# A change to a kernel

A Trainium2 kernel in raw Bass. Each change is traced through the code before it is run; then its result is given, and at the end why.

## The inputs

From the reference program:

~~~python
D_MODEL = 1024
BATCH = 1
SEQ = 256
DEPTH = 2
CHUNK = 64
Q_BLOCK = 128
D_MIX = D_MODEL
D_FF = 2816
CONV_K = 4
EPS = 1e-6
ROPE_THETA = 10000.0
GDN_HEADS = 4
GDN_DK = 64
GDN_DV = 64
GDN_QK_W = GDN_HEADS * GDN_DK
GDN_W = GDN_HEADS * GDN_DV
DIFF_HEADS = 4
DIFF_DH = 32
DIFF_DV = 2 * DIFF_DH
DIFF_QK_W = 2 * DIFF_HEADS * DIFF_DH
DIFF_W = DIFF_HEADS * DIFF_DV
SSD_HEADS = 4
SSD_P = 64
SSD_N = 128
SSD_G = 2
SSD_W = SSD_HEADS * SSD_P
MLSTM_HEADS = 4
MLSTM_DH = 64
MLSTM_W = MLSTM_HEADS * MLSTM_DH
IN_SPLITS = (GDN_QK_W, GDN_QK_W, GDN_W, GDN_W, GDN_HEADS, GDN_HEADS,
             DIFF_QK_W, DIFF_QK_W, DIFF_W,
             SSD_W, SSD_W + 2 * SSD_G * SSD_N, SSD_HEADS,
             MLSTM_W, MLSTM_W, MLSTM_W, MLSTM_W, MLSTM_HEADS, MLSTM_HEADS)
IN_COLS = sum(IN_SPLITS)
_first_inputs = first_inputs
_narrow_inputs = first_inputs
HEAD_DIM = 64
RET_HEADS = 4
RET_DK = 64
RET_DV = 128
DIL_HEADS = 4
SB_HEADS = 4
IN_WIDTH = sum(IN_SIZES)
BLOCK = 128
def setup_inputs(seed=0):
    out = dict(first_inputs(seed))
    for name, value in second_inputs(seed + 1).items():
        if name != "x":
            out[name + "_2"] = value
    return out
def setup_inputs(seed=0):
    import zlib
    import numpy as np
    out = dict(_drawn_inputs(seed))
    spreads = {}
    factors = {'b_ada_2': 2.992}
    for name, (base, spread) in spreads.items():
        noise = np.random.default_rng([zlib.crc32(name.encode()), seed]).standard_normal(out[name].shape)
        drawn = base * np.exp(spread * noise) if base else spread * noise
        out[name] = jnp.asarray(drawn.astype(out[name].dtype))
    for name, factor in factors.items():
        out[name] = (out[name] * factor).astype(out[name].dtype)
    return out
~~~

## The kernel

This version passes the check below. Parts that the changes do not touch are left out, as marked.

~~~python
from contextlib import ExitStack
import numpy as np
import concourse.bass as bass
from concourse import mybir
F32 = mybir.dt.float32
F32R = mybir.dt.float32r
BF16 = mybir.dt.bfloat16
ALU = mybir.AluOpType
ACT = mybir.ActivationFunctionType
AX = mybir.AxisListType.X
P = 128
SEQ = 256
TILES = SEQ // P
D = 1024
KT = D // P
DFF = 2816
FB = 256
NF = DFF // FB
DEPTH = 2
# ... lines 20 to 24 left out
SLOTS = 4
UNIT = 1024
UBUF = 3
CREDIT = 8
# ... lines 29 to 31 left out
SMALL = 20
SMALL_AT = 2
GROUPS = 6
MODC = 3 * KT
# ... lines 36 to 45 left out
C_IDENT, C_TRIU, C_ONES, C_SU, C_BLOCK = 0, 128, 256, 384, 512
# ... lines 47 to 62 left out
        self.sem, self.names, self.turn = sem, names.split(), 0
# ... lines 64 to 74 left out
def build(nc, t, out):
    ctx = ExitStack()
    def sb(name, shape, dt=F32):
        return ctx.enter_context(nc.sbuf_tensor(name, shape, dt))
    def sem(name):
        return ctx.enter_context(nc.semaphore(name))
    def steps(name, names):
        return Steps(sem(name), names)
    ps = ctx.enter_context(nc.psum_tensor("ps", [P, 8, 512], F32))
# ... lines 84 to 86 left out
    hT_hi, hT_lo = hT[:, 0, :, :], hT[:, 1, :, :]
    raw = sb("raw", [P, SLOTS, KT * FB])
    w_hi = sb("w_hi", [P, UBUF, UNIT], F32R)
    w_lo = sb("w_lo", [P, UBUF, UNIT], F32R)
# ... lines 91 to 101 left out
    ONES, SU = base[:, C_ONES:C_ONES + P], base[:, C_SU:C_SU + P]
    TU = base[:, C_TRIU:C_TRIU + SEQ]
    x_ready = sem("x_ready")
# ... lines 105 to 107 left out
    raw_in = [sem(f"raw_in{i}") for i in range(SLOTS)]
    unit_hi, unit_lo = sem("unit_hi"), sem("unit_lo")
    unit_done = sem("unit_done")
    silu_done, act_ready = sem("silu_done"), sem("act_ready")
    gate_part, gate_sum = sem("gate_part"), sem("gate_sum")
    up_part, up_sum = sem("up_part"), sem("up_sum")
    act_split, act_rest = sem("act_split"), sem("act_rest")
    proj_evac = sem("proj_evac")
# ... lines 116 to 125 left out
    ln_a = steps("ln_a", "root")
    def settle(eng):
# ... lines 128 to 147 stand in the diff
            o, c = ps[:, bank, s * SEQ:(s + 1) * SEQ], slice(s * P, (s + 1) * P)
            for k in range(4):
                nc.tensor.matmul(o, h_[:, k, c], hT_hi[:, 4 * half + k, :], start=(half == s == k == 0), stop=False)
                nc.tensor.matmul(o, h_[:, k, c], hT_lo[:, 4 * half + k, :], start=False, stop=False)
        unit_ready(pe, unit_lo, B, j)
        for s in range(2):
            o, c = ps[:, bank, s * SEQ:(s + 1) * SEQ], slice(s * P, (s + 1) * P)
            for k in range(4):
# ... lines 156 to 162 stand in the diff
            o, c = ps[:, bank + s, :].rearrange("p (z t) -> p z t", z=2), slice(s * P, (s + 1) * P)
            for k in range(4):
                nc.tensor.matmul(o, h_[:, k, c], hT[:, :, 4 * half + k, :], start=(half == k == 0), stop=False)
        unit_ready(pe, unit_lo, B, j)
        for s in range(2):
            c = slice(s * P, (s + 1) * P)
            for k in range(4):
                last = nc.tensor.matmul(ps[:, bank + s, 0:SEQ], l_[:, k, c], hT_hi[:, 4 * half + k, :], start=False,
# ... lines 171 to 177 stand in the diff
            for s in range(2):
                for k in range(4):
                    nc.tensor.matmul(ps[:, 4 + s, z * SEQ:(z + 1) * SEQ], h_[:, k, s * P:(s + 1) * P], hT[:, z, k, :],
                                     start=(z == k == 0), stop=False)
        unit_ready(pe, unit_lo, B, 0)
        for s in range(2):
            for k in range(4):
# ... lines 185 to 191 stand in the diff
        for tile in range(TILES):
            o, c = ps[:, bank, tile * width:(tile + 1) * width], slice(tile * P, (tile + 1) * P)
            for k in range(chunks):
                nc.tensor.matmul(o, hT_hi[:, 4 * half + k, c], h_[:, k, :], start=(half == tile == k == 0), stop=False)
                nc.tensor.matmul(o, hT_lo[:, 4 * half + k, c], h_[:, k, :], start=False, stop=False)
        unit_ready(pe, unit_lo, B, j)
        for tile in range(TILES):
            o, c = ps[:, bank, tile * width:(tile + 1) * width], slice(tile * P, (tile + 1) * P)
            for k in range(chunks):
                last = nc.tensor.matmul(o, hT_hi[:, 4 * half + k, c], l_[:, k, :], start=False,
                                        stop=(end and tile == 1 and k == chunks - 1))
        last.then_inc(unit_done, 1)
    def row_pair(pe, B, j, left):
# ... lines 205 to 211 stand in the diff
                        nc.tensor.matmul(ps[:, 2 * tile + half, :], part[:, c], w_hi[:, buf, half * 512:(half + 1) * 512],
                                         start=False, stop=False)
                unit_ready(pe, unit_lo, B, j + i)
                for half in range(2):
                    last = nc.tensor.matmul(ps[:, 2 * tile + half, :], left[i][0][:, c],
                                            w_lo[:, buf, half * 512:(half + 1) * 512], start=False, stop=i == 1)
                if tile == 1:
# ... lines 219 to 225 stand in the diff
            for i, part in enumerate(left):
                for half in range(2):
                    nc.tensor.matmul(ps[:, 2 * tile + half, :], part[:, c], w_hi[:, buf, half * 512:(half + 1) * 512],
                                     start=start and i == 0, stop=False)
        unit_ready(pe, unit_lo, B, j)
        for tile in range(TILES):
            c = slice(tile * P, (tile + 1) * P)
            for half in range(2):
                last = nc.tensor.matmul(ps[:, 2 * tile + half, :], left[0][:, c],
                                        w_lo[:, buf, half * 512:(half + 1) * 512], start=False, stop=stop)
        last.then_inc(unit_done, 1)
    def ffn_load(sp, l, slot, w, i):
        sp.dma_start(raw[:, slot, :], w[bass.ds(l, 1), i, :, :].rearrange("l i p n -> p (l i n)")).then_inc(
            raw_in[slot], 16)
    def ffn_sp(sp, B, l, wg, wu, wd, extra, between=None):
        sp.wait_ge(unit_lo, B + (CREDIT - 6))
        ffn_load(sp, l, 0, wg, slice(0, 1))
        sp.wait_ge(unit_lo, B + (CREDIT - 4))
        ffn_load(sp, l, 1, wu, slice(0, 1))
        sp.wait_ge(unit_lo, B + (2 + CREDIT))
        ffn_load(sp, l, 0, wg, slice(1, 2))
        sp.wait_ge(unit_lo, B + (4 + CREDIT))
        ffn_load(sp, l, 1, wu, slice(1, 2))
        ffn_load(sp, l, 2, wd, slice(0, 1))
        extra()
        if between:
            between(first_chunk)
        for first, end in FFN_LOOPS[1:] if between else ((2, NF),):
            with sp.Fori(first, end) as i:
                sp.wait_ge(unit_lo, B + i * 6 + (CREDIT - 4))
                ffn_load(sp, l, 0, wg, bass.ds(i, 1))
                sp.wait_ge(unit_lo, B + i * 6 + (CREDIT - 2))
                ffn_load(sp, l, 1, wu, bass.ds(i, 1))
                ffn_load(sp, l, 2, wd, bass.ds(i - 1, 1))
                if between and first == 2:
                    between(i - 1)
        ffn_load(sp, l, 3, wd, slice(NF - 1, NF))
    def ffn_pe(pe, B, f, g):
        left = lambda kk: (act_hi[:, kk, :], act_lo[:, kk, :])
        def gate_up(n, j, entry=False):
            pe.wait_ge(silu_done, n + 1)
            if entry:
# ... lines 268 to 285 stand in the diff
        pe.wait_ge(act_split, f * NF + NF)
        pe.wait_ge(act_rest, f * NF + NF + 1)
        row_pair(pe, B, 6 * NF - 2, [(hT_hi[:, kk, :], hT_lo[:, kk, :]) for kk in range(2)])
    def ffn_act(a, B, loads, f):
        def split_act(n, done, home=act_hi):
            a.wait_ge(act_ready, n + 2)
            a.wait_ge(unit_done, done)
            nc.scalar.activation(home[:, 0:FB // P, :].rearrange("p s t -> p (s t)"), act, ACT.Copy).then_inc(act_split, 1)
        def gate_copy(n, done):
            a.wait_ge(unit_done, done)
            a.wait_ge(up_sum, n + 1)
# ... lines 297 to 300 left out
        def up_copy(n, done):
# ... lines 302 to 325 stand in the diff
            nc.vector.tensor_tensor(home[:, 0:FB // P, :].rearrange("p s t -> p (s t)"), act,
                                    hi[:, 0:FB // P, :].rearrange("p s t -> p (s t)").bitcast(F32),
                                    ALU.subtract).then_inc(act_rest, 1)
        def halves(z, bank):
            return z.rearrange("p (s t) -> p s t", s=2), ps[:, bank:bank + 2, 0:SEQ]
        def gate_add(n):
# ... lines 332 to 334 left out
            nc.vector.tensor_tensor(out_, in_, part, ALU.add).then_inc(gate_sum, 1)
        def product(n):
            v.wait_ge(up_part, n + 1)
            v.wait_ge(act_rest, n + 1)
            out_, in_ = halves(act, 6)
            nc.vector.tensor_tensor(out_, in_, part, ALU.add).then_inc(up_sum, 1)
            v.wait_ge(silu_done, n + 2)
# ... lines 342 to 368 stand in the diff
        for k in range(KT):
# ... lines 370 to 374 left out
    def split_hi(a, i, A):
        nc.scalar.activation(hT_half(hT_hi, i), ps[:, 4 + 2 * i:6 + 2 * i, :], ACT.Copy).then_inc(A.done(f"hi{i}"), 1)
# ... lines 377 to 401 left out
    def pre_hi(a, g):
        for name, tile, b in PIECES:
# ... lines 404 to 418 stand in the diff
                                 accum_out=stat[:, 2 + tile:3 + tile]).then_inc(pre_ra.done(f"ssq{tile}"), 1)
# ... lines 420 to 428 stand in the diff
            v.wait_ge(pre_ra.sem, pre_ra.at(f"root{tile}", g))
            nc.vector.reciprocal(stat[:, 2 + tile:3 + tile], stat[:, 2 + tile:3 + tile]).then_inc(pre_rv.done(f"rstd{tile}"), 1)
# ... lines 431 to 444 stand in the diff
        nc.vector.tensor_tensor(tok[:], x[:], over(scale1, [P, TILES, D], 1), ALU.mult).then_inc(pre2_v.done("scaled"), 1)
        v.wait_ge(pre2_v.sem, pre2_v.at("scaled", g - 6))
# ... lines 447 to 453 stand in the diff
            if tile == 0:
# ... lines 455 to 457 left out
            nc.scalar.activation(hidden[:], acc(tile), ACT.Square,
                                 accum_out=stat[:, tile:tile + 1]).then_inc(post_a.done(f"ssq{tile}"), 1)
# ... lines 460 to 462 left out
    def post_dve(v, g):
        v.wait_ge(rows_in, g * 16 + 32)
        for tile in range(TILES):
# ... lines 466 to 472 left out
            nc.vector.scalar_tensor_tensor(x[:, tile, :], tok[:, tile, :], stat[:, tile:tile + 1],
                                           x[:, tile, :], ALU.mult, ALU.add).then_inc(x_ready, 8)
# ... lines 475 to 477 left out
    def ln_dve(v, h, ready, gate):
# ... lines 479 to 497 left out
        nc.vector.tensor_scalar(stat[:, 0:2], mv[:, :, 1], LN_EPS, None, ALU.add).then_inc(ln_v.done("var"), 1)
# ... lines 499 to 508 left out
        last.then_inc(x_ready, 16)
    def mixer_load(sp, B, ends, n, src, width=KT * FB):
        sp.wait_ge(unit_lo, B + (CREDIT + (ends[n - SLOTS] if n >= SLOTS else (-6, -4, -2, 0)[n])))
        sp.dma_start(raw[:, n % SLOTS, 0:width], src).then_inc(raw_in[n % SLOTS], 16)
    def mixer_units(ends, n):
        first = ends[n - 1] if n else 0
        return [(j, j - first) for j in range(first, ends[n])]
# ... lines 516 to 532 stand in the diff
        return nc.tensor.matmul(ps[:, bank, SEQ:SEQ + P], kT_s[:, P:SEQ], qT_t[:, P:SEQ], start=True, stop=True)
# ... lines 534 to 538 left out
        return nc.tensor.matmul(out, col.to_broadcast([P, P]), IDENT, start=True, stop=True)
# ... lines 540 to 547 left out
        def take(self, *shape):
            n = int(np.prod(shape))
            piece = arena[:, self.at:self.at + n]
            self.at += n
            assert self.at <= ARENA, (self.at, ARENA)
            if len(shape) == 2:
                piece = piece.rearrange("p (a b) -> p a b", a=shape[0])
            if len(shape) == 3:
                piece = piece.rearrange("p (a b c) -> p a b c", a=shape[0], b=shape[1])
            if len(shape) == 4:
                piece = piece.rearrange("p (a b c d) -> p a b c d", a=shape[0], b=shape[1], c=shape[2])
            return piece
# ... lines 560 to 619 left out
    con_in, par_in = sem("con_in"), sem("par_in")
# ... lines 621 to 652 left out
    def mixer1_pe(pe, B, l, g):
        def after(S, name):
            pe.wait_ge(S.sem, S.at(name, l))
        def project(n):
            pe.wait_ge(proj_evac, l * IN1 + n + 3)
            for j, half in mixer_units(ENDS1, n):
# ... lines 659 to 669 stand in the diff
            for odd in range(2):
                if odd:
                    after(T1, name + "_even")
                for h in (odd, odd + 2):
                    k_, q_ = kT[head(h), h // 2, :], qT[head(h), h // 2, :]
# ... lines 675 to 879 left out
    def mixer1_act(a, B, loads, l):
# ... lines 881 to 887 left out
        def projection(n):
            mixer_hi(a, B, ENDS1, n + 1, loads)
            a.wait_ge(unit_done, B + (ENDS1[n] + CREDIT))
            bank = 6 + n % 2
# ... lines 892 to 903 left out
            last.then_inc(proj_evac, 1)
        def softmax_exp(c):
            after(V1, f"nmax_d{c}")
            for j in range(4 * c, 4 * c + 4):
                for tile, part in enumerate((slice(0, P), slice(P, 384))):
# ... lines 909 to 915 stand in the diff
        nc.scalar.activation(cv[:, 0:4, :], cv[:, 0:4, :], ACT.Silu).then_inc(A1.done("silu_qk"), 1)
# ... lines 917 to 1010 left out
    def convolve(v, after, chunks, names, between=None):
# ... lines 1012 to 1024 left out
    def mixer1_dve(v, B, l):
# ... lines 1026 to 1043 left out
            nc.vector.tensor_tensor(X[:, i % 2, z:2, :], X[:, i % 2, z:2, :], ps[:, 1 + z:3, :],
                                    ALU.subtract).then_inc(inv_x, 1)
# ... lines 1046 to 1052 stand in the diff
        v.wait_ge(proj_evac, l * IN1 + 2 + 4)
        convolve(v, after, range(0, 4), ("cq0", "cq1", "cq2", "conv_qk"), lambda k: lo(3) if k == 1 else None)
        v.wait_ge(proj_evac, l * IN1 + SMALL_AT + 1 + 4)
        nc.vector.tensor_tensor(sp_x, small[:, :, 8:SMALL], over(par[:, R_SPB:R_SPB + 12], [P, TILES, 12], 1),
                                ALU.add).then_inc(V1.done("sp_in"), 1)
# ... lines 1058 to 1063 left out
        nc.vector.tensor_scalar(sp_u, sp_e, 1.0, None, ALU.add).then_inc(V1.done("sp_u"), 1)
        after(V1, "sp_u")
        nc.vector.tensor_scalar(sp_c, sp_u, -1.0, None, ALU.add).then_inc(V1.done("sp_um"), 1)
# ... lines 1067 to 1075 left out
        nc.vector.tensor_tensor(sp_x, sp_x, sp_l, ALU.add).then_inc(V1.done("sp_l"), 1)
        after(V1, "sp_l")
        nc.vector.tensor_tensor(sp_x, sp_x, sp_e, ALU.add).then_inc(V1.done("sp"), 1)
# ... lines 1079 to 1272 left out
        def norms(i, c, gains):
            h_ = slice(c.start // 64, c.stop // 64)
# ... lines 1275 to 1301 left out
    def mixer1_pool(p, l):
# ... lines 1303 to 1307 left out
        for name, buf in (("dec_g", dT), ("dec_s", dT2), ("dec_m", dT2)):
            after(A1, name)
            mask(buf).then_inc(G1.done(name), 1)
    m2 = Arena()
    con2 = m2.take(N2)
# ... lines 1313 to 1319 stand in the diff
    m2.at = mark2
    rot_in = m2.take(TILES, 4 * SEQ)
    rot = m2.take(TILES, 4 * SEQ)
    half = m2.take(TILES, 512)
    m2.at = mark2
    b1, b2, b3 = (m2.take(H, 384) for _ in range(3))
    m2.at = mark2 + 5 * 1024
# ... lines 1327 to 1337 left out
    RET = con2[:, C2_RET:C2_RET + H * 384].rearrange("p (h n) -> p h n", h=H)
    ROT = con2[:, C2_ROT:C2_ROT + 256].rearrange("p (z t k n) -> p z t k n", z=2, t=2, k=2)
# ... lines 1340 to 1381 stand in the diff
        nc.scalar.activation(mrow[:, 0, :].rearrange(two, b=2), ps[:, 0:2, :], ACT.Copy).then_inc(mod_a.done("shift"), 1)
        a.wait_ge(mod_t, 3 * h + 2)
        nc.scalar.activation(mrow[:, 1, :].rearrange(two, b=2), ps[:, 2:4, :], ACT.Identity,
                             bias=one[:]).then_inc(mod_a.done("scale"), 1)
        a.wait_ge(mod_t, 3 * h + 3)
        nc.scalar.activation(mrow[:, 2, :].rearrange(two, b=2), ps[:, 4:6, :], ACT.Identity, scale=0.5 if half else 1.0,
                             bias=half1[:] if half else one[:]).then_inc(mod_a.done("rows"), 1)
    def mod_pe(pe, h):
        pe.wait_ge(cols_v, GROUPS if h > 4 else 5 if h > 3 else 4)
        if h:
            pe.wait_ge(ln_v.sem, ln_v.at("gated", h - 1))
        else:
            pe.wait_ge(x_ready, 6 * 16 + 16)
        for part in range(3):
# ... lines 1396 to 1398 left out
            last.then_inc(mod_t, 1)
# ... lines 1400 to 1405 left out
    def mixer2_pe(pe, B, l, g):
        def after(S, name):
            pe.wait_ge(S.sem, S.at(name, l))
        for n in range(IN2):
            pe.wait_ge(proj_evac, l * IN2 + (DEPTH * IN1 + n + 1))
# ... lines 1411 to 1417 stand in the diff
                    for tile in range(TILES):
# ... lines 1419 to 1427 left out
        pe.wait_ge(proj_evac, l * IN2 + (DEPTH * IN1 + IN2 + 4))
# ... lines 1429 to 1432 left out
        for h in range(H):
            q_, k_ = rqk[head(h), 4 + h // 2, :], rqk[head(h), 6 + h // 2, :]
# ... lines 1435 to 1473 left out
    def mixer2_act(a, B, loads, l):
        def after(S, name):
# ... lines 1476 to 1482 stand in the diff
            if n < 4:
# ... lines 1484 to 1493 left out
            last.then_inc(proj_evac, 1)
# ... lines 1495 to 1520 left out
    def mixer2_dve(v, B, l):
        def after(S, name):
            v.wait_ge(S.sem, S.at(name, l))
        def rotate_q_k(tile):
            s_ = rot_in[:, tile, :].rearrange("p (k h z n) -> p k h z n", k=2, h=8, z=2)
            d_ = rot[:, tile, :].rearrange("p (k h z n) -> p k h z n", k=2, h=8, z=2)
# ... lines 1527 to 1533 stand in the diff
                v.wait_ge(proj_evac, l * IN2 + (DEPTH * IN1 + 4 + 4))
# ... lines 1535 to 1539 left out
        nc.vector.tensor_tensor(b2, ps[:, 0:4, 0:384], over(NEGC, [P, H, 384], 1), ALU.add).then_inc(V2.done("mask_d"), 1)
# ... lines 1541 to 1593 left out
    def mixer2_pool(p, l):
        def after(S, name):
            p.wait_ge(S.sem, S.at(name, l))
        after(V2, "t_b")
        d_ = diag(b3)
        nc.gpsimd.tensor_tensor(d_, d_, over(SU, [P, H, 2, P], 1, 1), ALU.mult).then_inc(G2.done("keep"), 1)
        after(A2, "exp_b")
        d_ = diag(b4)
# ... lines 1602 to 1608 stand in the diff
    bias_in = sem("bias_in")
    one_set = sem("one_set")
    out_sent = sem("out_sent")
    def rows_load(sp, g):
        sp.dma_start(rows[:].rearrange("p a b -> p (a b)"),
                     t["rows"][bass.ds(g + 1, 1), :].to_broadcast([P, 2 * D])).then_inc(rows_in, 16)
    block = ctx.enter_context(nc.Block())
    def units1(l):
        B = l * LU1
        return B, B + FU, B + (FU + ENDS1[-1])
    def units2(l):
        B = l * LU2 + DEPTH * LU1
        return B, B + FU, B + (FU + ENDS2[-1])
    def loads(l, mix, base):
        first = [l * (2 * n + mix) + b for n, b in zip(FFN_LOADS, base)]
        return first, [a + n for a, n in zip(first, FFN_LOADS)], [a + (n + mix) for a, n in zip(first, FFN_LOADS)]
    def loads1(l):
# ... lines 1626 to 1638 stand in the diff
            sp.wait_ge(pre_v.sem, pre_v.at("tok1", g))
            rows_load(sp, g)
        def layer_rows(l):
            norm_rows(l * 3)
            sp.dma_start(par, t["par"][bass.ds(l, 1), :].to_broadcast([P, NR])).then_inc(par_in, 16)
            sp.dma_start(fp, t["fpar"][bass.ds(l, 1), :, :].rearrange("l p n -> p (l n)")).then_inc(par_in, 16)
            if l == 0:
                sp.dma_start(con, t["con1"][:, NBASE:N1]).then_inc(con_in, 16)
                sp.dma_start(bcol[:], t["b_ada"]).then_inc(bias_in, 16)
# ... lines 1648 to 1668 stand in the diff
    @block.tensor
    def _(pe):
        pe.wait_ge(base_in, 16)
        pre_pe(pe, 0)
        for l in range(DEPTH):
# ... lines 1674 to 1689 stand in the diff
            B = units2(l)
# ... lines 1691 to 1699 stand in the diff
            pre_pe(pe, g + 2)
# ... lines 1701 to 1741 stand in the diff
    @block.vector
    def _(v):
        nc.vector.memset(one[:], 1.0).then_inc(one_set, 1)
        nc.vector.memset(half1[:], 0.5).then_inc(one_set, 1)
        nc.vector.memset(eps[:, 0:1], EPS).then_inc(one_set, 1)
# ... lines 1747 to 1795 stand in the diff
    i = np.arange(P)
# ... lines 1797 to 1820 left out
    con2 = np.zeros((P, N2), f32)
# ... lines 1822 to 1840 left out
def column_tiles(w, width=FB):
# ... lines 1842 to 1847 left out
def layout(i):
    con, con2 = tables()
# ... lines 1850 to 1861 left out
    w = i["w_in_2"]
# ... lines 1863 to 1871 stand in the diff
    r1 = np.concatenate([np.concatenate([none, post_g]), np.concatenate([pre_g, none])], 1)
    r2 = np.stack([i["ln_gain_2"], i["ln_bias_2"]], 2).reshape(6, 2, D)
# ... lines 1874 to 1896 left out
~~~

## The check

Each version is built for the chip and then run in the instruction-level simulator with its race detector on. The run must end, and the outputs must be finite and agree with the reference within bounds. A version can fail by a data race, a semaphore race, a deadlock, NaN or inf, wrong values, a read of memory that it has not written, or a refusal by the build. The simulator fills memory that was never written with NaN and refuses most reads of bytes that still belong to an earlier tile.

## Change 1, to the kernel above

~~~diff
--- before.py
+++ after.py
@@ -128,20 +128,29 @@
         eng.sem_inc(settled, 1)
     def acc(tile):
         return ps[:, 2 * tile:2 * tile + 2, :]
-    def hi_unit(a, B, j, buf, slot, loads, half, width=UNIT):
+    def home(B, j):
+        return (B + (j[1] if isinstance(j, tuple) else j)) % UBUF
+    def hi_unit(a, B, j, slot, loads, half, width=UNIT):
+        buf = home(B, j)
         if half == 0:
             a.wait_ge(raw_in[slot], loads * 16)
         a.wait_ge(unit_done, B + (j - UBUF + 1 + CREDIT if not isinstance(j, tuple) else j[0] + (j[1] - UBUF + 1 + CREDIT)))
         nc.scalar.activation(w_hi[:, buf, 0:width], raw[:, slot, half * UNIT:half * UNIT + width],
                              ACT.Copy).then_inc(unit_hi, 1)
-    def lo_unit(v, B, j, buf, slot, half, width=UNIT):
+    def lo_unit(v, B, j, slot, half, width=UNIT):
+        buf = home(B, j)
         v.wait_ge(unit_hi, B + (j + 1 if not isinstance(j, tuple) else j[0] + (j[1] + 1)))
         nc.vector.tensor_tensor(w_lo[:, buf, 0:width], raw[:, slot, half * UNIT:half * UNIT + width],
                                 w_hi[:, buf, 0:width].bitcast(F32), ALU.subtract).then_inc(unit_lo, 1)
+    def first_hi(a, B, loads):
+        hi_unit(a, B, 0, 0, loads[0] + 1, 0)
+    def first_lo(v, B):
+        lo_unit(v, B, 0, 0, 0)
     def unit_ready(pe, which, B, j):
         n = 1 + (CREDIT if which is unit_lo else 0)
         pe.wait_ge(which, B + (j + n if not isinstance(j, tuple) else j[0] + (j[1] + n)))
-    def feature_unit(pe, B, j, buf, bank, half):
+    def feature_unit(pe, B, j, bank, half):
+        buf = home(B, j)
         h_, l_ = (w[:, buf, :].rearrange("p (k n) -> p k n", k=4) for w in (w_hi, w_lo))
         unit_ready(pe, unit_hi, B, j)
         for s in range(2):
@@ -156,7 +165,8 @@
                 last = nc.tensor.matmul(o, l_[:, k, c], hT_hi[:, 4 * half + k, :], start=False,
                                         stop=(half == s == 1 and k == 3))
         last.then_inc(unit_done, 1)
-    def wide_unit(pe, B, j, buf, bank, half):
+    def wide_unit(pe, B, j, bank, half):
+        buf = home(B, j)
         h_, l_ = (w[:, buf, :].rearrange("p (k n) -> p k n", k=4) for w in (w_hi, w_lo))
         unit_ready(pe, unit_hi, B, j)
         for s in range(2):
@@ -171,7 +181,7 @@
                                         stop=(half == 1 and k == 3))
         last.then_inc(unit_done, 1)
     def entry_unit(pe, B, g):
-        h_, l_ = (w[:, 0, :].rearrange("p (k n) -> p k n", k=4) for w in (w_hi, w_lo))
+        h_, l_ = (w[:, home(B, 0), :].rearrange("p (k n) -> p k n", k=4) for w in (w_hi, w_lo))
         unit_ready(pe, unit_hi, B, 0)
         for z, come in enumerate((pre_half_hi, pre_half_lo)):
             come(pe, g)
@@ -185,7 +195,8 @@
                 last = nc.tensor.matmul(ps[:, 4 + s, 0:SEQ], l_[:, k, s * P:(s + 1) * P], hT_hi[:, k, :],
                                         start=False, stop=False)
         last.then_inc(unit_done, 1)
-    def token_unit(pe, B, j, buf, bank, half, width=FB, chunks=4):
+    def token_unit(pe, B, j, bank, half, width=FB, chunks=4):
+        buf = home(B, j)
         h_, l_ = (w[:, buf, 0:chunks * width].rearrange("p (k n) -> p k n", k=chunks) for w in (w_hi, w_lo))
         end = half == 1 or chunks == KT
         unit_ready(pe, unit_hi, B, j)
@@ -205,7 +216,7 @@
         for tile in range(TILES):
             c = slice(tile * P, (tile + 1) * P)
             for i in range(2):
-                buf = (j + i) % UBUF
+                buf = home(B, j + i)
                 unit_ready(pe, unit_hi, B, j + i)
                 for part in left[i]:
                     for half in range(2):
@@ -219,7 +230,8 @@
                     last.then_inc(unit_done, 1)
             if tile == 0:
                 last.then_inc(acc_half, 1)
-    def row_unit(pe, B, j, buf, left, start, stop):
+    def row_unit(pe, B, j, left, start, stop):
+        buf = home(B, j)
         unit_ready(pe, unit_hi, B, j)
         for tile in range(TILES):
             c = slice(tile * P, (tile + 1) * P)
@@ -268,18 +280,18 @@
                 entry_unit(pe, B, g)
                 pre_done(pe, g)
             else:
-                wide_unit(pe, B, j(0), j(0)[1] % UBUF, 4, 0)
-            wide_unit(pe, B, j(1), (j(1) if not isinstance(j(1), tuple) else j(1)[1]) % UBUF, 4, 1)
+                wide_unit(pe, B, j(0), 4, 0)
+            wide_unit(pe, B, j(1), 4, 1)
             pe.wait_ge(act_ready, n + 1)
-            wide_unit(pe, B, j(2), (j(2) if not isinstance(j(2), tuple) else j(2)[1]) % UBUF, 6, 0)
-            wide_unit(pe, B, j(3), (j(3) if not isinstance(j(3), tuple) else j(3)[1]) % UBUF, 6, 1)
+            wide_unit(pe, B, j(2), 6, 0)
+            wide_unit(pe, B, j(3), 6, 1)
         gate_up(f * NF, lambda r: r, True)
         def full_round(i, start):
             gate_up(f * NF + i, lambda r: (i * 6, r - 2))
             pe.wait_ge(act_split, f * NF + i)
             pe.wait_ge(act_rest, f * NF + i + 1)
-            row_unit(pe, B, (i * 6, 2), 2, left(0), start, False)
-            row_unit(pe, B, (i * 6, 3), 0, left(1), False, False)
+            row_unit(pe, B, (i * 6, 2), left(0), start, False)
+            row_unit(pe, B, (i * 6, 3), left(1), False, False)
         full_round(1, True)
         with pe.Fori(2, NF) as i:
             full_round(i, False)
@@ -302,24 +314,24 @@
             a.wait_ge(unit_done, done)
             nc.scalar.activation(part, ps[:, 6:8, SEQ:512], ACT.Copy).then_inc(up_part, 1)
         for r in range(1, 4):
-            hi_unit(a, B, r if r >= UBUF - 1 else UBUF - 1, r % UBUF, r // 2, loads[r // 2] + 1, r % 2)
+            hi_unit(a, B, r, r // 2, loads[r // 2] + 1, r % 2)
         gate_copy(f * NF, B + (2 + CREDIT))
         silu(f * NF)
         with a.Fori(1, NF) as i:
             for r in range(2):
-                hi_unit(a, B, (i * 6, r - 2), (r - 2) % UBUF, 0, loads[0] + i + 1, r)
+                hi_unit(a, B, (i * 6, r - 2), 0, loads[0] + i + 1, r)
             up_copy(f * NF + i - 1, B + i * 6 + (CREDIT - 2))
             split_act(f * NF + i - 1, B + i * 6 + (CREDIT - 2))
             for r in range(2, 4):
-                hi_unit(a, B, (i * 6, r - 2), (r - 2) % UBUF, 1, loads[1] + i + 1, r - 2)
+                hi_unit(a, B, (i * 6, r - 2), 1, loads[1] + i + 1, r - 2)
             gate_copy(f * NF + i, B + i * 6 + CREDIT)
-            hi_unit(a, B, (i * 6, 2), 2, 2, loads[2] + i, 0)
+            hi_unit(a, B, (i * 6, 2), 2, loads[2] + i, 0)
             silu(f * NF + i)
-            hi_unit(a, B, (i * 6, 3), 0, 2, loads[2] + i, 1)
+            hi_unit(a, B, (i * 6, 3), 2, loads[2] + i, 1)
         up_copy(f * NF + (NF - 1), B + (NF * 6 - 4 + CREDIT))
-        hi_unit(a, B, 6 * NF - 2, (6 * NF - 2) % UBUF, 3, loads[3] + 1, 0)
+        hi_unit(a, B, 6 * NF - 2, 3, loads[3] + 1, 0)
         split_act(f * NF + (NF - 1), B + (NF * 6 - 4 + CREDIT), hT_hi)
-        hi_unit(a, B, 6 * NF - 1, (6 * NF - 1) % UBUF, 3, loads[3] + 1, 1)
+        hi_unit(a, B, 6 * NF - 1, 3, loads[3] + 1, 1)
     def ffn_dve(v, B, f, between=None):
         def rest_act(n, home=act_lo, hi=act_hi):
             v.wait_ge(act_split, n + 1)
@@ -342,27 +354,27 @@
             v.wait_ge(up_sum, n + 2)
             nc.vector.tensor_tensor(act, silu_g, act, ALU.mult).then_inc(act_ready, 1)
         for r in range(1, 4):
-            lo_unit(v, B, r, r % UBUF, r // 2, r % 2)
+            lo_unit(v, B, r, r // 2, r % 2)
         gate_add(f * NF)
         for first, end in FFN_LOOPS if between else ((1, NF),):
             with v.Fori(first, end) as i:
                 for r in range(2):
-                    lo_unit(v, B, (i * 6, r - 2), (r - 2) % UBUF, 0, r)
+                    lo_unit(v, B, (i * 6, r - 2), 0, r)
                 product(f * NF + i - 1)
                 rest_act(f * NF + i - 1)
                 for r in range(2, 4):
-                    lo_unit(v, B, (i * 6, r - 2), (r - 2) % UBUF, 1, r % 2)
+                    lo_unit(v, B, (i * 6, r - 2), 1, r % 2)
                 gate_add(f * NF + i)
                 for r in range(4, 6):
-                    lo_unit(v, B, (i * 6, r - 2), (r - 2) % UBUF, 2, r % 2)
+                    lo_unit(v, B, (i * 6, r - 2), 2, r % 2)
                 if between and first == 1:
                     between(first_chunk)
                 if between and first == 2:
                     between(i - 1)
         product(f * NF + (NF - 1))
-        lo_unit(v, B, 6 * NF - 2, (6 * NF - 2) % UBUF, 3, 0)
+        lo_unit(v, B, 6 * NF - 2, 3, 0)
         rest_act(f * NF + (NF - 1), hT_lo, hT_hi)
-        lo_unit(v, B, 6 * NF - 1, (6 * NF - 1) % UBUF, 3, 1)
+        lo_unit(v, B, 6 * NF - 1, 3, 1)
     def ffn_end(B):
         return unit_done, B + (6 * NF + CREDIT)
     def transposes_pe(tile):
@@ -404,15 +416,13 @@
             a.wait_ge(pre_t.sem, pre_t.at(f"trans{name}", g))
             nc.scalar.activation(tile_of(hT_hi, tile)[:, b], tile_bank(tile)[:, b], ACT.Copy).then_inc(
                 pre_a.done(f"hi{name}"), 1)
-    def pre_lo(v, g, B):
+    def pre_lo(v, g):
         for name, tile, b in PIECES:
-            if name == "1b":
-                lo_unit(v, B, 0, 0, 0, 0)
             v.wait_ge(pre_a.sem, pre_a.at(f"hi{name}", g))
             nc.vector.tensor_tensor(tile_of(hT_lo, tile)[:, b], tile_bank(tile)[:, b],
                                     tile_of(hT_hi, tile)[:, b].bitcast(F32), ALU.subtract).then_inc(
                                         pre_v.done(f"lo{name}"), 1)
-    def pre_act(a, g, B, loads):
+    def pre_act(a, g):
         for tile in range(TILES):
             a.wait_ge(x_ready, g * 16 + 8 * tile + 8)
             nc.scalar.activation(hidden[:].rearrange("p a b -> p (a b)"), x[:, tile, :], ACT.Square,
@@ -420,9 +430,8 @@
             a.wait_ge(pre_ra.sem, pre_ra.at(f"ssq{tile}", g))
             nc.scalar.activation(stat[:, 2 + tile:3 + tile], stat[:, 2 + tile:3 + tile], ACT.Sqrt, scale=1.0 / D,
                                  bias=eps[:, 0:1]).then_inc(pre_ra.done(f"root{tile}"), 1)
-        hi_unit(a, B, UBUF - 1, 0, 0, loads[0] + 1, 0)
         pre_hi(a, g)
-    def pre_dve(v, g, B, between=None):
+    def pre_dve(v, g):
         v.wait_ge(rows_in, g * 16 + 16)
         for tile in range(TILES):
             v.wait_ge(x_ready, g * 16 + 8 * tile + 8)
@@ -431,14 +440,11 @@
             v.wait_ge(pre_rv.sem, pre_rv.at(f"rstd{tile}", g))
             nc.vector.scalar_tensor_tensor(tok[:, tile, :], x[:, tile, :], stat[:, 2 + tile:3 + tile], rows[:, 1, :],
                                            ALU.mult, ALU.mult).then_inc(pre_v.done(f"tok{tile}"), 1)
-        if between:
-            between()
-        pre_lo(v, g, B)
-    def pre2_act(a, g, B, loads):
+        pre_lo(v, g)
+    def pre2_act(a, g):
         a.wait_ge(x_ready, g * 16 + 16)
-        hi_unit(a, B, UBUF - 1, 0, 0, loads[0] + 1, 0)
         pre_hi(a, g)
-    def pre2_dve(v, g, B):
+    def pre2_dve(v, g):
         shift, scale1 = mrow[:, 0, :], mrow[:, 1, :]
         v.wait_ge(x_ready, g * 16 + 16)
         v.wait_ge(mod_a.sem, mod_a.at("rows", g - 6))
@@ -447,7 +453,7 @@
         for tile in range(TILES):
             nc.vector.tensor_tensor(tok[:, tile, :], tok[:, tile, :], shift, ALU.add).then_inc(
                 pre_v.done(f"tok{tile}"), 1)
-        pre_lo(v, g, B)
+        pre_lo(v, g)
     def post_act(a, g, which, weight, ready):
         nc.scalar.activation(stat[:, 7:8], one[:], ACT.Sqrt).then_inc(post_a.done("table"), 1)
         for tile in range(TILES):
@@ -516,17 +522,17 @@
     def mixer_hi(a, B, ends, n, loads):
         for j, half in mixer_units(ends, n):
             width = UNIT if ends[n] - (ends[n - 1] if n else 0) == 2 else KT * SMALL
-            hi_unit(a, B, max(j, UBUF - 1), j % UBUF, n % SLOTS, loads[n % SLOTS] + (n // SLOTS + 1), half, width)
+            hi_unit(a, B, j, n % SLOTS, loads[n % SLOTS] + (n // SLOTS + 1), half, width)
     def mixer_lo(v, B, ends, n):
         for j, half in mixer_units(ends, n):
             width = UNIT if ends[n] - (ends[n - 1] if n else 0) == 2 else KT * SMALL
-            lo_unit(v, B, j, j % UBUF, n % SLOTS, half, width)
+            lo_unit(v, B, j, n % SLOTS, half, width)
     def out_product(pe, B, ends, first):
         for n in range(first, first + WO):
             for j, half in mixer_units(ends, n):
                 k = 2 * (n - first) + half
                 if k < KT - 2:
-                    row_unit(pe, B, j, j % UBUF, (hT_hi[:, k, :], hT_lo[:, k, :]), k == 0, False)
+                    row_unit(pe, B, j, (hT_hi[:, k, :], hT_lo[:, k, :]), k == 0, False)
         row_pair(pe, B, ends[first + WO - 1] - 2, [(hT_hi[:, k, :], hT_lo[:, k, :]) for k in (KT - 2, KT - 1)])
     def scores_T(bank, kT_s, qT_t, h):
         nc.tensor.matmul(ps[:, bank, 0:SEQ], kT_s[:, 0:P], qT_t[:, 0:SEQ], start=True, stop=True)
@@ -659,11 +665,11 @@
                 if n == 0:
                     (pre_done if half else pre_half_lo)(pe, g)
                 if n == SMALL_AT:
-                    token_unit(pe, B, j, j % UBUF, 6 + n % 2, 0, SMALL, KT)
+                    token_unit(pe, B, j, 6 + n % 2, 0, SMALL, KT)
                 elif n < 7 or n in (10, 11):
-                    feature_unit(pe, B, j, j % UBUF, 6 + n % 2, half)
+                    feature_unit(pe, B, j, 6 + n % 2, half)
                 else:
-                    token_unit(pe, B, j, j % UBUF, 6 + n % 2, half)
+                    token_unit(pe, B, j, 6 + n % 2, half)
         def head(h):
             return slice(64 * (h % 2), 64 * (h % 2) + 64)
         def head_scores(name, first, kT, qT):
@@ -909,7 +915,7 @@
                     last = nc.scalar.activation(dS[:, j, part], dS[:, j, part], ACT.Exp, scale=32.0 ** -0.5,
                                                 bias=rmax[:, tile, j:j + 1], accum_out=coef[:, tile, j:j + 1])
             last.then_inc(A1.done(f"exp_d{c}"), 1)
-        hi_unit(a, B, UBUF - 1, 1, 0, loads[0] + 1, 1)
+        hi_unit(a, B, 1, 0, loads[0] + 1, 1)
         for n in range(4):
             projection(n)
         after(V1, "conv_qk")
@@ -1046,7 +1052,7 @@
         v.wait_ge(par_in, l * 32 + 32)
         v.wait_ge(con_in, 16)
         nc.vector.memset(u[:, :, 0:PAD], 0.0).then_inc(pads, 1)
-        lo_unit(v, B, 1, 1, 0, 1)
+        lo_unit(v, B, 1, 0, 1)
         for n in range(1, 3):
             lo(n)
         v.wait_ge(pads, l + 1)
@@ -1313,7 +1319,6 @@
     m2.at = max(m2.at, N1 - NBASE + NR + NFP)
     mrow = m2.take(3, D)
     mark2 = m2.at
-    ada = m2.take(3 * D)
     ada_w = m2.take(3 * D)
     m2.at = max(m2.at, PART_AT)
     part = m2.take(2, SEQ)
@@ -1340,42 +1345,33 @@
     c_in, cond_done = sem("c_in"), sem("cond_done")
     ada_acc = sem("ada_acc")
     ada_in = sem("ada_in")
-    cols_t, cols_v, mod_t = sem("cols_t"), sem("cols_v"), sem("mod_t")
+    cols_v, mod_t = sem("cols_v"), sem("mod_t")
     T2 = steps("mix2_t", "qkt sc_r zt sc_d o_r between trans_d o_d o_b trans")
     A2 = steps("mix2_a", "rqk abs_b e_b l_b exp_d root_r pT exp_b o_b hi0 hi1")
     V2 = steps("mix2_v", "ra1 rb1 rc1 rd1 re1 rf1 ra2 rb2 rc2 rd2 re2 rf2 w_r mask_d max_d sub_d stats_r aggr_r var_r sp_b t_b "
                          "rstd_r norm_r cnt_d sum_d rec_d exp_arg gated o_d lo0 lo1")
     G2 = steps("mix2_g", "keep a")
-    def chunk_sp(sp, n, h, k, stage):
+    def chunk_sp(sp, n, k, stage):
         if k is first_chunk:
             sp.wait_ge(x_ready, stage * 16 + 16)
         k_ = 0 if k is first_chunk else k
         sp.wait_ge(ada_acc, n * KT + k_ + 1)
-        sp.dma_start(ada_w, t["w_ada"][h, slice(0, 1) if k is first_chunk else bass.ds(k, 1), :, :]
+        sp.dma_start(ada_w, t["w_ada"][n:n + 1, slice(0, 1) if k is first_chunk else bass.ds(k, 1), :, :]
                      .rearrange("h k p n -> p (h k n)")).then_inc(ada_in, 16)
     first_chunk = object()
     def chunk_dve(v, n, k):
         k_ = 0 if k is first_chunk else k
         v.wait_ge(ada_in, n * (KT * 16) + k_ * 16 + 16)
-        v.wait_ge(ada_acc, n * KT + k_ + 1)
-        if k is first_chunk:
-            v.wait_ge(cols_t, n + 1)
-            nc.vector.tensor_scalar(ada, ada_w, cond[:, 0:1], None, ALU.mult).then_inc(ada_acc, 1)
-        else:
-            nc.vector.scalar_tensor_tensor(ada, ada_w, cond[:, bass.ds(k, 1)], ada, ALU.mult,
-                                           ALU.add).then_inc(ada_acc, 1)
-    def cols_pe(pe, n):
-        pe.wait_ge(ada_acc, n * KT + (KT + 1))
-        for c in range(MODC):
-            last = nc.tensor.matmul(ps[:, 6, c:c + 1], ada[:, c * P:(c + 1) * P], ONES[:, 0:1], start=True, stop=True)
-        last.then_inc(cols_t, 1)
-    def cols_dve(v, n, where):
-        v.wait_ge(cols_t, n + 2)
-        v.wait_ge(bias_in, 16)
-        nc.vector.tensor_tensor(modc[:, where, :].rearrange("p a c -> p (a c)"), ps[:, 6, 0:MODC],
-                                bcol[:, where, :].rearrange("p a c -> p (a c)"), ALU.add).then_inc(cols_v, 1)
-    def cols_done(pe, n):
-        pe.wait_ge(cols_v, n + 1)
+        for b in range(3):
+            block = ada_w[:, b * D:(b + 1) * D]
+            last = nc.vector.scalar_tensor_tensor(
+                block, block, 1.0, cond[:], ALU.mult, ALU.mult,
+                accum_out=modc[:, n, b:b + 1] if k is first_chunk else modc[:, n, bass.ds(k * 3 + b, 1)])
+        last.then_inc(ada_acc, 1)
+    def cols_pool(p, n):
+        p.wait_ge(ada_acc, n * KT + (KT + 1))
+        p.wait_ge(bias_in, 16)
+        nc.gpsimd.tensor_tensor(modc[:, n, :], modc[:, n, :], bcol[:, n, :], ALU.add).then_inc(cols_v, 1)
     def mod_act(a, h, half):
         two = "p (b n) -> p b n"
         a.wait_ge(mod_t, 3 * h + 1)
@@ -1411,7 +1407,7 @@
             for j, half_ in mixer_units(ENDS2, n):
                 if n == 0:
                     (pre_done if half_ else pre_half_lo)(pe, g)
-                (feature_unit if n in (4, 5) else token_unit)(pe, B, j, j % UBUF, 4 + n % 4, half_)
+                (feature_unit if n in (4, 5) else token_unit)(pe, B, j, 4 + n % 4, half_)
             if n == 10:
                 after(V2, "rf2")
                 for c in range(8):
@@ -1476,7 +1472,7 @@
             a.wait_ge(S.sem, S.at(name, l))
         for n in range(IN2):
             if n == 0:
-                hi_unit(a, B, UBUF - 1, 1, 0, loads[0] + 1, 1)
+                hi_unit(a, B, 1, 0, loads[0] + 1, 1)
             mixer_hi(a, B, ENDS2, n + 1, loads)
             a.wait_ge(unit_done, B + (ENDS2[n] + CREDIT))
             two = ps[:, 4 + n % 4, :].rearrange("p (a b) -> p a b", a=2)
@@ -1527,7 +1523,7 @@
             rotate(V2, after, tile + 1, (s_[:, :, :, 0, :], s_[:, :, :, 1, :]), (d_[:, :, :, 0, :], d_[:, :, :, 1, :]),
                    over(ROT[:, 0, tile, :, :], [P, 2, 8, 32], 2), over(ROT[:, 1, tile, :, :], [P, 2, 8, 32], 2),
                    half[:, tile, :].rearrange("p (k h n) -> p k h n", k=2, h=8))
-        lo_unit(v, B, 1, 1, 0, 1)
+        lo_unit(v, B, 1, 0, 1)
         for n in range(IN2):
             mixer_lo(v, B, ENDS2, n + 1)
             if n in (8, 9):
@@ -1602,7 +1598,7 @@
         nc.gpsimd.tensor_tensor(d_, d_, over(SU, [P, H, 2, P], 1, 1), ALU.mult).then_inc(G2.done("a"), 1)
     eps = sb("eps", [P, 2])
     one, half1 = sb("one", [P, 1]), sb("half1", [P, 1])
-    cond = sb("cond", [P, KT])
+    cond = sb("cond", [P, D])
     first = sb("first", [P, 9])
     modc = sb("modc", [P, GROUPS, MODC])
     bcol = sb("bcol", [P, GROUPS, MODC])
@@ -1626,13 +1622,13 @@
         return loads(l, MIX1, [0] * SLOTS)
     def loads2(l):
         return loads(l, MIX2, [DEPTH * (2 * n + MIX1) for n in FFN_LOADS])
-    def ada_sp(sp, n, h, stage):
-        return lambda k: chunk_sp(sp, n, h, k, stage)
+    def ada_sp(sp, n, stage):
+        return lambda k: chunk_sp(sp, n, k, stage)
     @block.sync
     def _(sp):
         sp.dma_start(x[:], t["x"].rearrange("(a p) d -> p a d", p=P)).then_inc(x_ready, 16)
         sp.dma_start(base[:], t["con1"][:, 0:NBASE]).then_inc(base_in, 16)
-        sp.dma_start(cond[:], t["c"][:, :]).then_inc(c_in, 16)
+        sp.dma_start(cond[:], t["c"][:, :].to_broadcast([P, D])).then_inc(c_in, 16)
         sp.dma_start(rows[:].rearrange("p a b -> p (a b)"),
                      t["rows"][0:1, :].to_broadcast([P, 2 * D])).then_inc(rows_in, 16)
         def norm_rows(g):
@@ -1648,21 +1644,21 @@
         def half_rows(g):
             sp.wait_ge(x_ready, g * 16 + 16)
             rows_load(sp, g)
+            if g == 6:
+                sp.dma_start(con2, t["con2"][:, :]).then_inc(con_in, 16)
         for l in range(DEPTH):
             B = units1(l)
-            ffn_sp(sp, B[0], l, t["g1"], t["u1"], t["d1"], lambda: layer_rows(l), ada_sp(sp, l * 2, bass.ds(l * 2, 1), l * 3))
+            ffn_sp(sp, B[0], l, t["g1"], t["u1"], t["d1"], lambda: layer_rows(l), ada_sp(sp, l * 2, l * 3))
             mixer1_sp(sp, B[1], l, lambda: norm_rows(l * 3 + 1))
             ffn_sp(sp, B[2], l, t["g2"], t["u2"], t["d2"], lambda: norm_rows(l * 3 + 2),
-                   ada_sp(sp, l * 2 + 1, bass.ds(l * 2 + 1, 1), l * 3 + 2))
-        sp.wait_ge(x_ready, DEPTH * 48 + 16)
-        sp.dma_start(con2, t["con2"][:, :]).then_inc(con_in, 16)
+                   ada_sp(sp, l * 2 + 1, l * 3 + 2))
         for l in range(DEPTH):
             B = units2(l)
             ffn_sp(sp, B[0], l, t["g3"], t["u3"], t["d3"], lambda: half_rows(l * 3 + 6),
-                   ada_sp(sp, 4, slice(4, 5), 6) if l == 0 else None)
+                   ada_sp(sp, 4, 6) if l == 0 else None)
             mixer2_sp(sp, B[1], l, lambda: half_rows(l * 3 + 7))
             ffn_sp(sp, B[2], l, t["g4"], t["u4"], t["d4"], lambda: half_rows(l * 3 + 8),
-                   ada_sp(sp, 5, slice(5, 6), 8) if l == 0 else None)
+                   ada_sp(sp, 5, 8) if l == 0 else None)
         sp.wait_ge(x_ready, 12 * 16 + 16)
         sp.dma_start(out.rearrange("(a p) d -> p a d", p=P), x[:]).then_inc(out_sent, 16)
         sp.wait_ge(out_sent, 16)
@@ -1674,16 +1670,12 @@
             g = l * 3
             B = units1(l)
             ffn_pe(pe, B[0], l * 2, g)
-            cols_pe(pe, l * 2)
             pre_pe(pe, g + 1)
-            cols_done(pe, l * 2)
             mixer1_pe(pe, B[1], l, g + 1)
             pre_pe(pe, g + 2)
             ffn_pe(pe, B[2], l * 2 + 1, g + 2)
-            cols_pe(pe, l * 2 + 1)
             if l == 0:
                 pre_pe(pe, g + 3)
-            cols_done(pe, l * 2 + 1)
         mod_pe(pe, 0)
         for l in range(DEPTH):
             g, h = l * 3 + 6, l * 3
@@ -1691,9 +1683,6 @@
             pre_pe(pe, g)
             ffn_pe(pe, B[0], l * 2 + 4, g)
             mod_pe(pe, h + 1)
-            if l == 0:
-                cols_pe(pe, 4)
-                cols_done(pe, 4)
             pre_pe(pe, g + 1)
             mixer2_pe(pe, B[1], l, g + 1)
             mod_pe(pe, h + 2)
@@ -1701,41 +1690,50 @@
             ffn_pe(pe, B[2], l * 2 + 5, g + 2)
             if l == 0:
                 mod_pe(pe, h + 3)
-                cols_pe(pe, 5)
-                cols_done(pe, 5)
     @block.scalar
     def _(a):
         a.wait_ge(one_set, 4)
         a.wait_ge(c_in, 16)
         nc.scalar.activation(cond[:], cond[:], ACT.Silu).then_inc(cond_done, 1)
-        pre_act(a, 0, units1(0)[0], loads1(0)[0])
+        first_hi(a, units1(0)[0], loads1(0)[0])
+        pre_act(a, 0)
         for l in range(DEPTH):
             g = l * 3
             B, n = units1(l), loads1(l)
             ffn_act(a, B[0], n[0], l * 2)
+            first_hi(a, B[1], n[1])
             post_act(a, g, 1, 0.5, ffn_end(B[0]))
-            pre_act(a, g + 1, B[1], n[1])
+            pre_act(a, g + 1)
             mixer1_act(a, B[1], n[1], l)
+            first_hi(a, B[2], n[2])
             post_act(a, g + 1, 0, 1.0, (unit_done, B[2] + CREDIT))
-            pre_act(a, g + 2, B[2], n[2])
+            pre_act(a, g + 2)
             ffn_act(a, B[2], n[2], l * 2 + 1)
+            if l == 0:
+                first_hi(a, units1(1)[0], loads1(1)[0])
+            else:
+                first_hi(a, units2(0)[0], loads2(0)[0])
             post_act(a, g + 2, 1, 0.5, ffn_end(B[2]))
             if l == 0:
-                pre_act(a, g + 3, units1(1)[0], loads1(1)[0])
+                pre_act(a, g + 3)
         mod_act(a, 0, True)
         for l in range(DEPTH):
             g, h = l * 3 + 6, l * 3
             B, n = units2(l), loads2(l)
-            pre2_act(a, g, B[0], n[0])
+            pre2_act(a, g)
             ffn_act(a, B[0], n[0], l * 2 + 4)
+            first_hi(a, B[1], n[1])
             ln_act(a, h)
             mod_act(a, h + 1, False)
-            pre2_act(a, g + 1, B[1], n[1])
+            pre2_act(a, g + 1)
             mixer2_act(a, B[1], n[1], l)
+            first_hi(a, B[2], n[2])
             ln_act(a, h + 1)
             mod_act(a, h + 2, True)
-            pre2_act(a, g + 2, B[2], n[2])
+            pre2_act(a, g + 2)
             ffn_act(a, B[2], n[2], l * 2 + 5)
+            if l == 0:
+                first_hi(a, units2(1)[0], loads2(1)[0])
             ln_act(a, h + 2)
             if l == 0:
                 mod_act(a, h + 3, True)
@@ -1747,49 +1745,54 @@
         nc.vector.memset(eps[:, 1:2], EPS / 0.25).then_inc(one_set, 1)
         nc.vector.memset(v_m[:, :, :, 64:65], 1.0).then_inc(ones_set, 1)
         for i, (credit, n) in enumerate(((unit_lo, CREDIT), (unit_done, CREDIT), (silu_done, 1), (act_ready, 1),
-                                         (proj_evac, 4), (ada_acc, 1), (cols_t, 1), (up_sum, 1), (act_rest, 1))):
+                                         (proj_evac, 4), (ada_acc, 1), (up_sum, 1), (act_rest, 1))):
             nc.vector.memset(first[:, i:i + 1], 0.0).then_inc(credit, n)
-        pre_dve(v, 0, units1(0)[0])
+        first_lo(v, units1(0)[0])
+        pre_dve(v, 0)
         v.wait_ge(cond_done, 1)
         for l in range(DEPTH):
             g = l * 3
             B = units1(l)
             ffn_dve(v, B[0], l * 2, lambda k: chunk_dve(v, l * 2, k))
+            first_lo(v, B[1])
             post_dve(v, g)
-            pre_dve(v, g + 1, B[1], lambda: cols_dve(v, l * 2, slice(l * 2, l * 2 + 1)))
+            pre_dve(v, g + 1)
             mixer1_dve(v, B[1], l)
+            first_lo(v, B[2])
             post_dve(v, g + 1)
-            pre_dve(v, g + 2, B[2])
+            pre_dve(v, g + 2)
             ffn_dve(v, B[2], l * 2 + 1, lambda k: chunk_dve(v, l * 2 + 1, k))
+            first_lo(v, units1(1)[0] if l == 0 else units2(0)[0])
             post_dve(v, g + 2)
-            last_cols = lambda: cols_dve(v, l * 2 + 1, slice(l * 2 + 1, l * 2 + 2))
             if l == 0:
-                pre_dve(v, g + 3, units1(1)[0], last_cols)
-            else:
-                last_cols()
-        v.wait_ge(con_in, 32)
+                pre_dve(v, g + 3)
         for l in range(DEPTH):
             g, h = l * 3 + 6, l * 3
             B = units2(l)
-            pre2_dve(v, g, B[0])
+            pre2_dve(v, g)
             ffn_dve(v, B[0], l * 2 + 4, (lambda k: chunk_dve(v, 4, k)) if l == 0 else None)
+            first_lo(v, B[1])
             ln_dve(v, h, ffn_end(B[0]), mrow[:, 2, :])
+            pre2_dve(v, g + 1)
+            v.wait_ge(con_in, 32)
+            mixer2_dve(v, B[1], l)
+            first_lo(v, B[2])
+            ln_dve(v, h + 1, (unit_done, B[2] + CREDIT), mrow[:, 2, :])
+            pre2_dve(v, g + 2)
+            ffn_dve(v, B[2], l * 2 + 5, (lambda k: chunk_dve(v, 5, k)) if l == 0 else None)
             if l == 0:
-                cols_dve(v, 4, slice(4, 5))
-            pre2_dve(v, g + 1, B[1])
-            mixer2_dve(v, B[1], l)
-            ln_dve(v, h + 1, (unit_done, B[2] + CREDIT), mrow[:, 2, :])
-            pre2_dve(v, g + 2, B[2])
-            ffn_dve(v, B[2], l * 2 + 5, (lambda k: chunk_dve(v, 5, k)) if l == 0 else None)
+                first_lo(v, units2(1)[0])
             ln_dve(v, h + 2, ffn_end(B[2]), mrow[:, 2, :])
-            if l == 0:
-                cols_dve(v, 5, slice(5, 6))
     @block.gpsimd
     def _(p):
-        with p.Fori(0, DEPTH) as l:
+        for l in range(DEPTH):
+            cols_pool(p, l * 2)
             mixer1_pool(p, l)
-        for l in range(DEPTH):
-            mixer2_pool(p, l)
+            cols_pool(p, l * 2 + 1)
+        cols_pool(p, 4)
+        mixer2_pool(p, 0)
+        cols_pool(p, 5)
+        mixer2_pool(p, 1)
     ctx.close()
 def tables():
     f32 = np.float32
@@ -1863,9 +1866,9 @@
     a["w_in_2"] = column_tiles(np.concatenate([w[:, :, c:c + 256] for c in
                                                (0, 256, 1536, 1792, 2304, 2560, 512, 768, 1024, 1280, 2048, 2816)], 2))
     a["w_out_2"] = row_tiles(i["w_out_2"])
-    a["w_ada"] = i["w_ada_2"].reshape(DEPTH, KT, P, 3, 3 * D).transpose(0, 3, 1, 2, 4).reshape(GROUPS, KT, P, 3 * D)
+    a["w_ada"] = (i["w_ada_2"].reshape(DEPTH, D, 3, KT, 3, P).transpose(0, 2, 3, 5, 4, 1).reshape(GROUPS, KT, P, 3 * D))
     a["b_ada"] = i["b_ada_2"].reshape(GROUPS, MODC, P).transpose(2, 0, 1)
-    a["c"] = np.ascontiguousarray(i["c_2"].reshape(KT, P).T)
+    a["c"] = i["c_2"].reshape(1, D)
     pre_g = np.stack([i[f"{s}_pre_g"] for s in ("ffn1", "mix", "ffn2")], 1).reshape(6, 1, D)
     post_g = np.stack([i[f"{s}_post_g"] for s in ("ffn1", "mix", "ffn2")], 1).reshape(6, 1, D)
     none = np.zeros((1, 1, D), np.float32)
~~~

### Trace

1. The hunks in order.
- `home(B, j)` gives the weight buffer `(B + j) % UBUF`; it replaces the `buf` argument in the hi, lo and matmul unit helpers, and the `max(j, UBUF - 1)` clamps go.
- `first_hi`/`first_lo` take unit 0 out of `pre_act`, `pre2_act` and `pre_lo`, ahead of the `post_*`/`ln_*` work.
- The arena loses `ada`; `ada_w` moves to `mark2`, and `part` may move.
- `chunk_dve` becomes three dot products with `accum_out` into `modc`; `cols_pe`, `cols_dve`, `cols_done`, `cols_t` and their use of PSUM bank 6 go; `cols_pool` adds the bias.
- `cond` grows to `[P, D]`, by broadcast DMA.
- The `con2` load moves into `half_rows(6)`; the DVE wait `con_in, 32` moves to before `mixer2_dve`.
- The Pool loop becomes Python; `w_ada` and `c` get new layouts.

2. Do all users of a unit name one buffer? `home` drops `j[0]`, which is `i*6`, a multiple of 3. For B=105, unit (6,-2): ACT, DVE and PE all get 103 % 3 = 1; the true unit 109 % 3 = 1. Unit (i*6, 3) gives (B+3)%3 on all three engines. `row_pair` uses integer `j + i`, for instance 6*11-2 = 64. All agree.

3. Does the weaker ACT wait protect a buffer? `hi_unit` waits `unit_done` for B + j - 2 + 8. That value means units up to B+j-3 are finished, and B+j-3 is the previous holder of `(B+j) % 3`. At j=0 across a phase edge the previous holder is B-3, still right because rotation is now global. At B=0 the wait is 6, met by the credit of 8. `w_lo` is written after `unit_hi` reaches B+j+1, which follows that ACT wait. Closed for both buffers.

4. Is unit 0 produced exactly once per phase, in the same order on ACT and DVE? Phases 0; 1, 2; 3 (`units1(1)[0]`); 4, 5; 6 (`units2(0)[0]` in the l=1 branch); 7, 8; 9; 10, 11 appear on both engines. Each matching `loads` list is the one of its phase, so the `raw_in[0]` threshold fits. Loops in ffn start at r=1, and the mixers issue unit 1 explicitly.

5. Can `first_hi` before the post step deadlock? It needs unit B-3 done and load 0. After ffn, B-3 is the last round's second row unit, while `row_pair` holds B-2 and B-1, whose hi units ACT has already issued. After a mixer, B-3 is a `row_unit` needing hT parts that ACT and DVE made earlier. Ffn loads need `unit_lo` only up to B-7. For phase 6 the old `sp.wait_ge(x_ready, DEPTH * 48 + 16)` before the loads would block, since x_ready 112 comes after `first_hi`; that wait is removed. In `mixer1_sp`/`mixer2_sp` the position of `extra` relative to load 0 is in left-out lines; the credits (-6, -4, -2, 0) of `mixer_load` only make sense when loads run ahead of the phase edge. No cycle on the printed lines.

6. Is raw slot 0 overwritten early? The last ffn slot-0 units are 6*10-2 and 6*10-1, that is 58 and 59 of 66. The mixer's load 0 waits for units through 66-7 = 59. Exact.

7. Do the new dot products compute the old columns? Group column is c*128 + p. The new layout splits it (KT, 3, P), so c = k*3+b, and places [k, p, b, row]. Chunk k, block b writes `modc[:, n, k*3+b]` with the sum over 1024 rows times silu(c), matching `bcol`'s (MODC, P) order. k=0 writes 0..2, k=4 writes 12..14, k=7 writes 21..23: all 24 columns written before Pool reads. `cond` is [P, D] with the row broadcast, and DVE still waits `cond_done`.

8. Is the operand form legal? Both tensors are SBUF at the same start partition, with an immediate 1.0; output equals in0 exactly, so no shifted overlap arises. A dynamic `bass.ds` slice on DVE was used before for `cond`. Whether the builder takes `accum_out` on `scalar_tensor_tensor` with a register offset is not settled by a printed line; the Trainium skill on the Vector engine treats an accumulator output as a second instruction with its own destination, and ACT uses of `accum_out` here likewise write never-preset columns.

9. Is dropping the DVE wait on `ada_acc` safe? It guarded the running sum in `ada`; now each op has its own block and column, with no read of an earlier op's result. The next DMA into `ada_w` waits n*8 + k + 1, one increment by the third op. The skill gives the VectorE queue as strict FIFO, and the passing `softmax_exp` signals several ops through the last. Closed.

10. Pool: `cols_pool(n)` waits ada_acc n*8+9, which with credit 1 is all eight chunks, and `bias_in`. Order 0, mixer, 1, 2, mixer, 3, 4, mixer2, 5, mixer2 follows the phases. `mod_pe` waits cols_v 4, 5, 6 for groups up to 3, 4, 5. Operands are SBUF, which GpSimd may use.

11. Does the arena shift hit live data? `ada_w` occupies mark2 to mark2+3072, formerly `ada`, live in the same ffn stages. `part` starts at max(mark2+3072, PART_AT), never past its old end and inside bytes formerly clobbered by `ada_w` or `part`; it is disjoint from the new `ada_w`. So data that survives, `v_m` ones included, is not newly touched. First DMAs wait x_ready 16, 48, 64, 96, 112, 144, after the previous phase.

12. Does the late `con2` load race? It still waits x_ready 6*16+16 = 112, the old DEPTH*48+16. Its bytes lie below `mrow` and `mark2`. Readers ROT and RET belong to mixer2, and DVE waits `con_in` 32 first; a reader on another engine with no V2 wait would need a left-out line. `pre2_dve` reads only mrow, x and tok.

13. Removed PSUM use: without `cols_pe`, bank 6 loses a writer and its guards together. The remaining writers keep their own waits, for instance `act_ready` in `gate_up` and `proj_evac` in the mixers' projections. `cond` adds 4064 bytes; no printed total shows an excess.

14. Forecast: no printed line yields a certain fault. The riskiest access is unit 0's early write into a rotating buffer, closed by the `unit_done` wait at B - 2 + CREDIT. Residual doubt lies with the mixer SP order, the `accum_out` form and SBUF space. A pass is expected.

Verdict before the run: it passes the check (chance of passing: 75 in 100).

### Result

The version passed the check.

## Why change 1 passed

A near version deadlocked:

~~~text
DeadlockException: Deadlock detected!
simulate(): machine quiescent with 41 timeline(s) still parked — deadlock:
  core 0 I-11933: parked on SemWait { wait: SyncWait { sync_type: semaphore, id: 108, ant_name: Some("unit_hi"), wait_mode: sem_ge_imm, wait_value: Some(343), wait_reg: None }, receive_overhead_ns: 7 }
  core 0 I-12991: parked on SemWait { wait: SyncWait { sync_type: semaphore, id: 148, ant_name: Some("ada_acc"), wait_mode: sem_ge_imm, wait_value: Some(41), wait_reg: None }, receive_overhead_ns: 8 }
[cut]
~~~

From that version to this one:

~~~diff
--- before.py
+++ after.py
@@ -1645,4 +1645,6 @@
             sp.wait_ge(x_ready, g * 16 + 16)
             rows_load(sp, g)
+            if g == 6:
+                sp.dma_start(con2, t["con2"][:, :]).then_inc(con_in, 16)
         for l in range(DEPTH):
             B = units1(l)
@@ -1651,6 +1653,4 @@
             ffn_sp(sp, B[2], l, t["g2"], t["u2"], t["d2"], lambda: norm_rows(l * 3 + 2),
                    ada_sp(sp, l * 2 + 1, l * 3 + 2))
-        sp.wait_ge(x_ready, DEPTH * 48 + 16)
-        sp.dma_start(con2, t["con2"][:, :]).then_inc(con_in, 16)
         for l in range(DEPTH):
             B = units2(l)
@@ -1767,5 +1767,4 @@
             if l == 0:
                 pre_dve(v, g + 3)
-        v.wait_ge(con_in, 32)
         for l in range(DEPTH):
             g, h = l * 3 + 6, l * 3
@@ -1776,4 +1775,5 @@
             ln_dve(v, h, ffn_end(B[0]), mrow[:, 2, :])
             pre2_dve(v, g + 1)
+            v.wait_ge(con_in, 32)
             mixer2_dve(v, B[1], l)
             first_lo(v, B[2])
~~~

The easiest break was phase 6. `first_hi(a, units2(0)[0], loads2(0)[0])` now precedes `post_act(a, g + 2, 1, 0.5, ffn_end(B[2]))`, and on DVE the matching `first_lo` precedes `post_dve`. Unit 0 therefore needs its slot-0 load before `post_dve` makes the last `x_ready` increments: 16 + 6 × 16 = 112.

The near version kept `sp.wait_ge(x_ready, DEPTH * 48 + 16)`, also 112, ahead of that load. SP waits for `post_dve`, DVE in `first_lo` for `unit_hi`, and ACT in `first_hi` for `raw_in[0]`. The message does not name engines. The wait for `unit_hi` 343 is likely `first_lo`, B + 1 with B = 342. `ada_acc` 41 is 4 × 8 + 9, Pool in `cols_pool(p, 4)`, a consequence.

This version lets phase 6's opening weight loads go first. The con2 load follows inside `half_rows(6)`, still behind `x_ready` 112. DVE's `v.wait_ge(con_in, 32)` moves to just before `mixer2_dve`; left ahead of phase 6, it would block the DVE work that SP needs before reaching `half_rows` (not run).

In the kernel before the change, `pre2_act` waited for `x_ready` before `hi_unit`, so the SP wait closed no cycle. The deciding rule comes from the code: an engine's waits hold back its later instructions.

The trace in hindsight. Step 5 decided it: it named the removed SP wait, the value 112 and `first_hi` standing before it.

One slip, also in step 5: "Ffn loads need `unit_lo` only up to B-7" holds for load 0 only. Load 1 waits `B + (CREDIT - 4)`, through B-5, and later loads need units of the phase itself. Unit 0 needs load 0 alone, so the conclusion stands.

Steps 5, 11, 12 and 13 leaned on left-out lines: the mixer SP order, `PART_AT`, other con2 readers and the space total. Step 8 left open the register-offset `accum_out`. The pass settles these for the build and the simulator; the chip is not run. Step 12 checked the moved con2 load but did not say that the DVE wait had to move with it. Its "`pre2_dve` reads only mrow, x and tok" is too narrow: `pre_lo`, which it calls, also reads PSUM and `hT_hi`. Neither is a con2 view on the printed lines, so the conclusion stands.

To carry over. When a unit's production is hoisted above the step that signals the previous phase's end, check each wait on the loading queue that precedes that unit's load. If a load moves later for this, its consumer's wait must move past the work that the new place depends on.
